# A change to a kernel

A Trainium2 kernel in Tile. Each change is traced through the code before it is run; then its result is given, and at the end why.

## The inputs

From the reference program:

~~~python
D_MODEL = 1024
BATCH = 1
SEQ = 2048
DEPTH = 1
D_MIX = D_MODEL
D_SSM = D_MIX // 2
D_CONV = D_MIX - D_SSM
SSM_GROUP = 16
N_SSM_GROUPS = D_SSM // SSM_GROUP
SSM_STATE = 64
CONV_HEAD_DIM = 64
N_CONV_HEADS = D_CONV // CONV_HEAD_DIM
CONV_WIDTH = 3
D_IN_PROJ = D_SSM + 3 * D_CONV
D_FF = 4 * D_MODEL
RMS_EPS = 1e-6
DT_MIN = 1e-3
DT_MAX = 1e-1
kernel_name = "hymba_s5_shortconv_sandwich_block"
_first_inputs = setup_inputs
_narrow_inputs = setup_inputs
~~~

The reference program's inputs, by name, type and shape:

~~~text
x: float32 [1, 2048, 1024]
g_pre_mix: float32 [1, 1024]
w_in: float32 [1, 1024, 2048]
lam_re: float32 [1, 32, 64]
lam_im: float32 [1, 32, 64]
log_dt: float32 [1, 32]
b_re: float32 [1, 32, 64, 16]
b_im: float32 [1, 32, 64, 16]
c_re: float32 [1, 32, 16, 64]
c_im: float32 [1, 32, 16, 64]
d_skip: float32 [1, 32, 16]
w_glu: float32 [1, 512, 512]
conv_w: float32 [1, 3, 512]
g_ssm_out: float32 [1, 512]
g_conv_out: float32 [1, 512]
w_out: float32 [1, 1024, 1024]
g_post_mix: float32 [1, 1024]
g_pre_mlp: float32 [1, 1024]
w_up: float32 [1, 1024, 4096]
w_down: float32 [1, 4096, 1024]
g_post_mlp: float32 [1, 1024]
~~~

## The kernel

This version passes the check below.

~~~python
import math
from contextlib import ExitStack
import concourse.bass as bass
import concourse.tile as tile
from concourse import mybir
from concourse._compat import with_exitstack
from concourse.masks import make_identity
F32 = mybir.dt.float32
F32R = mybir.dt.float32r
BF16 = mybir.dt.bfloat16
I32 = mybir.dt.int32
AF = mybir.ActivationFunctionType
ALU = mybir.AluOpType
PSUM = bass.MemoryType.PSUM
DRAM = bass.MemoryType.DRAM
P = 128
D = 1024
L = 2048
DM = 512
NG = 32
NS = 64
GH = 16
DFF = 4096
EPS = 1e-6
TC = 8
NCH = L // TC
BLK = 512
HALF = 1024
CB = BLK // TC
MAGIC = 1.5 * 2.0**23
MAGIC14 = 1.5 * 2.0 ** (23 - 14)
LN2_HI = 0.693359375
LN2_LO = 0.693147180559945309417 - LN2_HI
EXP_C = [1.0 / math.factorial(k) for k in range(1, 8)]
SIN_C = [(-1.0) ** k / math.factorial(2 * k + 1) for k in range(1, 7)]
COS_C = [(-1.0) ** k / math.factorial(2 * k) for k in range(1, 8)]
INV2PI = 0.15915494309189533577
INV_C1 = round(INV2PI * 2**14) / 2.0**14
INV_C2 = round((INV2PI - INV_C1) * 2**26) / 2.0**26
INV_C3 = INV2PI - INV_C1 - INV_C2
TWO_PI_BELOW = 6.283185
GELU_A = 1.0 / 0.044715
GELU_S = 2.0 * math.sqrt(2.0 / math.pi) * 0.044715
@with_exitstack
def block_kernel(
    ctx: ExitStack,
    tc: tile.TileContext,
    x: bass.AP,
    xt: bass.AP,
    w_u: bass.AP,
    w_cv: bass.AP,
    w_glu: bass.AP,
    w_out: bass.AP,
    w_up: bass.AP,
    w_down: bass.AP,
    lam_re: bass.AP,
    lam_im: bass.AP,
    log_dt: bass.AP,
    b_re: bass.AP,
    b_im: bass.AP,
    c_re: bass.AP,
    c_im: bass.AP,
    d_skip: bass.AP,
    g_pre_mix: bass.AP,
    g_ssm: bass.AP,
    g_conv: bass.AP,
    conv_w: bass.AP,
    g_post_mix: bass.AP,
    g_pre_mlp: bass.AP,
    g_post_mlp: bass.AP,
    out: bass.AP,
):
    nc = tc.nc
    V, A, G, T = nc.vector, nc.scalar, nc.gpsimd, nc.tensor
    def mm3(ps, lhs, rhs, start, stop):
        (lh, ll), (rh, rl) = lhs, rhs
        T.matmul(ps, lh, rh, start=start, stop=False)
        T.matmul(ps, lh, rl, start=False, stop=False)
        T.matmul(ps, ll, rh, start=False, stop=stop)
    ctx.enter_context(tc.manual_schedule(engines={mybir.EngineType.PE, mybir.EngineType.Pool}))
    const = ctx.enter_context(tc.tile_pool(name="const", bufs=1))
    dram = ctx.enter_context(tc.tile_pool(name="dram", bufs=1, space=DRAM))
    ident = const.tile([P, P], F32, name="ident")
    make_identity(nc, ident)
    ones = const.tile([P, P], F32, name="ones")
    G.memset(ones, 1.0)
    nhalf = const.tile([P, 8], F32, name="nhalf")
    G.memset(nhalf, -0.5)
    gpm = const.tile([P, 8], F32, name="gpm")
    nc.sync.dma_start(out=gpm, in_=g_pre_mix)
    rho = const.tile([P, 16], F32, name="rho")
    s2 = const.tile([P, 16], F32, name="s2")
    ztail = const.tile([P, 4, 2], F32, name="ztail")
    G.memset(ztail, 0.0)
    u_d = [dram.tile([8, P, NCH], F32, name=f"u_d{q}") for q in range(4)]
    y_d = [dram.tile([8, P, NCH], F32, name=f"y_d{q}") for q in range(4)]
    yc_d = [dram.tile([P, L], F32, name=f"yc_d{i}") for i in range(4)]
    x1_d = [dram.tile([P, D], F32, name=f"x1_d{t}") for t in range(16)]
    def rstd(dst, src, n, inv, tmp):
        G.tensor_scalar(tmp[:, :n], src, inv, EPS, op0=ALU.mult, op1=ALU.add)
        G.tensor_tensor(dst, tmp[:, :n], nhalf[:, :n], op=ALU.pow)
    pa = ExitStack()
    pl = ExitStack()
    prm = pl.enter_context(tc.tile_pool(name="prm", bufs=1, reuse_waits="tile"))
    ssm = pl.enter_context(tc.tile_pool(name="ssm", bufs=1, reuse_waits="tile"))
    act = pa.enter_context(tc.tile_pool(name="act", bufs=1, side="right", reuse_waits="tile"))
    psA = pa.enter_context(tc.tile_pool(name="psA", bufs=1, space=PSUM))
    def ps_tile(tag, shape=(P, BLK)):
        return psA.tile(list(shape), F32, name=tag, bufs={"mm": 4, "S": 1, "Y": 1, "pr": 2}[tag])
    def wrk():
        return act.tile([P, BLK], F32, name="wrk", bufs=6)
    def raw_tile():
        return act.tile([P, BLK], F32, name="raw", bufs=6)
    xt_v = xt.rearrange("(k p) t -> p k t", p=P)
    xb = {}
    rb = act.tile([P, 4, BLK], F32, name="rb", bufs=1)
    sqa = {}
    def load_x_k(blk, k, sums):
        raw = raw_tile()
        nc.sync.dma_start(out=raw, in_=xt_v[:, k, blk * BLK:(blk + 1) * BLK])
        h = act.tile([P, BLK], F32R, name="xh", bufs=16)
        l = act.tile([P, BLK], F32R, name="xl", bufs=16)
        A.activation(h, raw, AF.Copy, scale=gpm[:, k:k + 1])
        V.scalar_tensor_tensor(l, raw, gpm[:, k:k + 1], h.bitcast(F32), op0=ALU.mult, op1=ALU.subtract)
        xb.setdefault(blk, {})[k] = (h, l)
        if sums:
            sum_x_k(blk, k, raw)
        return raw
    def sum_x_k(blk, k, raw):
        if k == 0:
            sqa[blk] = wrk()
            A.activation(sqa[blk], raw, AF.Square)
        else:
            s = wrk()
            A.activation(s, raw, AF.Square)
            V.tensor_tensor(sqa[blk], sqa[blk], s, op=ALU.add)
    def split(dst_h, dst_l, raw, eng):
        A.activation(dst_h, raw, AF.Copy)
        eng.tensor_tensor(dst_l, raw, dst_h.bitcast(F32), op=ALU.subtract)
    def load_w(src, eng):
        raw = raw_tile()
        nc.sync.dma_start(out=raw, in_=src)
        h = act.tile([P, DM], F32R, name="wh", bufs=8)
        l = act.tile([P, DM], F32R, name="wl", bufs=8)
        split(h, l, raw, eng)
        return h, l
    def load_cv(ct):
        a, b = (load_w(w_cv[ct][:, j, :], V) for j in range(2))
        return [(w[0][:, P * k:P * k + P], w[1][:, P * k:P * k + P]) for w in (a, b) for k in range(4)]
    def proj(ps, w, blk):
        for k in range(8):
            mm3(ps, w[k], xb[blk][k], k == 0, k == 7)
    pss = {}
    def rho_ss(blk):
        p = ps_tile("pr", (P, 4))
        for t in range(4):
            T.matmul(p[:, t:t + 1], sqa[blk][:, t * P:(t + 1) * P], ones[:, 0:1], start=True, stop=True)
        tmp = act.tile([P, 4], F32, name="rtmp", bufs=2)
        V.tensor_scalar(tmp, p, 1.0 / D, EPS, op0=ALU.mult, op1=ALU.add)
        G.tensor_tensor(rho[:, 4 * blk:4 * blk + 4], tmp, nhalf[:, :4], op=ALU.pow)
    def rho_bc(blk):
        p = ps_tile("pr")
        for t in range(4):
            dg = act.tile([P, P], F32, name="dg", bufs=2)
            G.tensor_scalar(dg, ident, rho[:, 4 * blk + t:4 * blk + t + 1], 1.0, op0=ALU.mult, op1=ALU.mult)
            T.matmul(p[:, t * P:(t + 1) * P], ones, dg, start=True, stop=True)
        A.activation(rb[:, blk, :], p, AF.Copy)
    def u_out(q, blk, ps):
        ut = wrk().rearrange("p (s c) -> p s c", s=8)
        V.tensor_tensor(ut, ps.rearrange("p (c s) -> p s c", s=8),
                        rb[:, blk, :].rearrange("p (c s) -> p s c", s=8), op=ALU.mult)
        nc.sync.dma_start(out=u_d[q][:, :, blk * CB:(blk + 1) * CB].rearrange("s p c -> p s c"), in_=ut)
    def t16(name, n=16):
        return prm.tile([P, n], F32, name=name)
    _tmp = [0]
    def tmp16():
        _tmp[0] += 1
        return prm.tile([P, 16], F32, name="ptmp", bufs=10)
    def vexp(dst, src, scale=1.0):
        xs = tmp16()
        V.tensor_scalar(xs, src, scale, 88.7, op0=ALU.mult, op1=ALU.min)
        V.tensor_scalar(xs, xs, -88.0, None, op0=ALU.max)
        k = tmp16()
        V.tensor_scalar(k, xs, 1.0 / math.log(2.0), MAGIC, op0=ALU.mult, op1=ALU.add)
        V.tensor_scalar(k, k, MAGIC, 127.0, op0=ALU.subtract, op1=ALU.min)
        r = tmp16()
        V.scalar_tensor_tensor(r, k, -LN2_HI, xs, op0=ALU.mult, op1=ALU.add)
        V.scalar_tensor_tensor(r, k, -LN2_LO, r, op0=ALU.mult, op1=ALU.add)
        q = tmp16()
        V.tensor_scalar(q, r, EXP_C[6], None, op0=ALU.mult)
        for i in range(5, -1, -1):
            V.scalar_tensor_tensor(q, q, EXP_C[i], r, op0=ALU.add, op1=ALU.mult)
        ki = prm.tile([P, 16], I32, name="ki", bufs=2)
        V.tensor_scalar(ki, k, 127.0, float(2**23), op0=ALU.add, op1=ALU.mult)
        V.scalar_tensor_tensor(dst, q, 1.0, ki.bitcast(F32), op0=ALU.add, op1=ALU.mult)
    pm = {}
    def ssm_params():
        ld = lambda ap, n: cl(ap, n)
        def cl(ap, name, shape=(P, 16)):
            t = prm.tile(list(shape), F32, name=name)
            nc.sync.dma_start(out=t, in_=ap)
            return t
        lr = cl(lam_re, "lr")
        li = cl(lam_im, "li")
        ldt = cl(log_dt, "ldt")
        Br = cl(b_re, "br", (P, 16, GH))
        Bi = cl(b_im, "bi", (P, 16, GH))
        Cr = cl(c_re, "cr", (P, 16, GH))
        Ci = cl(c_im, "ci", (P, 16, GH))
        dsk = cl(d_skip, "dsk", (GH, NG))
        dt = t16("dt")
        vexp(dt, ldt)
        lrdt = t16("lrdt")
        V.tensor_tensor(lrdt, lr, dt, op=ALU.mult)
        w = t16("w")
        V.tensor_tensor(w, li, dt, op=ALU.mult)
        mag = t16("mag")
        vexp(mag, lrdt)
        r8 = t16("r8")
        vexp(r8, lrdt, 8.0)
        wh = t16("whi")
        V.tensor_scalar(wh.bitcast(I32), w.bitcast(I32), -4096, None, op0=ALU.bitwise_and)
        wl = t16("wlo")
        V.tensor_tensor(wl, w, wh, op=ALU.subtract)
        t1 = t16("t1")
        V.tensor_scalar(t1, wh, INV_C1, None, op0=ALU.mult)
        n1 = tmp16()
        V.tensor_scalar(n1, t1, MAGIC, MAGIC, op0=ALU.add, op1=ALU.subtract)
        f1 = t16("f1")
        V.tensor_tensor(f1, t1, n1, op=ALU.subtract)
        e = t16("e")
        V.tensor_scalar(e, w, INV_C3, None, op0=ALU.mult)
        V.scalar_tensor_tensor(e, wl, INV_C2, e, op0=ALU.mult, op1=ALU.add)
        V.scalar_tensor_tensor(e, wh, INV_C2, e, op0=ALU.mult, op1=ALU.add)
        V.scalar_tensor_tensor(e, wl, INV_C1, e, op0=ALU.mult, op1=ALU.add)
        al = t16("al")
        n2 = tmp16()
        V.tensor_tensor(al, f1, e, op=ALU.add)
        V.tensor_scalar(n2, al, MAGIC, MAGIC, op0=ALU.add, op1=ALU.subtract)
        V.tensor_tensor(f1, f1, n2, op=ALU.subtract)
        V.tensor_tensor(al, f1, e, op=ALU.add)
        h = t16("h")
        V.tensor_scalar(h, al, math.pi, None, op0=ALU.mult)
        z = t16("z")
        V.tensor_tensor(z, h, h, op=ALU.mult)
        sp = tmp16()
        V.tensor_scalar(sp, z, SIN_C[5], None, op0=ALU.mult)
        for i in range(4, -1, -1):
            V.scalar_tensor_tensor(sp, sp, SIN_C[i], z, op0=ALU.add, op1=ALU.mult)
        sh = t16("sh")
        V.scalar_tensor_tensor(sh, sp, 1.0, h, op0=ALU.add, op1=ALU.mult)
        cp = tmp16()
        V.tensor_scalar(cp, z, COS_C[6], None, op0=ALU.mult)
        for i in range(5, -1, -1):
            V.scalar_tensor_tensor(cp, cp, COS_C[i], z, op0=ALU.add, op1=ALU.mult)
        sn = t16("sn")
        V.scalar_tensor_tensor(sn, cp, 1.0, sh, op0=ALU.add, op1=ALU.mult)
        V.tensor_scalar(sn, sn, 2.0, None, op0=ALU.mult)
        cs = t16("cs")
        V.tensor_tensor(cs, sh, sh, op=ALU.mult)
        V.tensor_scalar(cs, cs, -2.0, 1.0, op0=ALU.mult, op1=ALU.add)
        pr = prm.tile([P, 16, 9], F32, name="powr")
        pi = prm.tile([P, 16, 9], F32, name="powi")
        V.memset(pr[:, :, 0:1], 1.0)
        V.memset(pi[:, :, 0:1], 0.0)
        V.tensor_tensor(pr[:, :, 1], mag, cs, op=ALU.mult)
        V.tensor_tensor(pi[:, :, 1], mag, sn, op=ALU.mult)
        for m in (1, 2, 4):
            n = m
            ar = pr[:, :, m:m + 1].to_broadcast([P, 16, n])
            ai = pi[:, :, m:m + 1].to_broadcast([P, 16, n])
            src_r, src_i = pr[:, :, 1:1 + n], pi[:, :, 1:1 + n]
            ta = prm.tile([P, 16, 4], F32, name="ta")
            tb = prm.tile([P, 16, 4], F32, name="tb")
            V.tensor_tensor(ta[:, :, :n], src_r, ar, op=ALU.mult)
            V.tensor_tensor(tb[:, :, :n], src_i, ai, op=ALU.mult)
            V.tensor_tensor(pr[:, :, 1 + m:1 + m + n], ta[:, :, :n], tb[:, :, :n], op=ALU.subtract)
            ta = prm.tile([P, 16, 4], F32, name="ta")
            tb = prm.tile([P, 16, 4], F32, name="tb")
            V.tensor_tensor(ta[:, :, :n], src_r, ai, op=ALU.mult)
            V.tensor_tensor(tb[:, :, :n], src_i, ar, op=ALU.mult)
            V.tensor_tensor(pi[:, :, 1 + m:1 + m + n], ta[:, :, :n], tb[:, :, :n], op=ALU.add)
        den = t16("den")
        d2 = tmp16()
        V.tensor_tensor(den, lr, lr, op=ALU.mult)
        V.tensor_tensor(d2, li, li, op=ALU.mult)
        V.tensor_tensor(den, den, d2, op=ALU.add)
        V.reciprocal(den, den)
        nr = t16("nr")
        V.tensor_scalar(nr, pr[:, :, 1], 1.0, None, op0=ALU.subtract)
        ni = pi[:, :, 1]
        cr_ = t16("coefr")
        ci_ = t16("coefi")
        ta_ = tmp16()
        tb_ = tmp16()
        V.tensor_tensor(ta_, nr, lr, op=ALU.mult)
        V.tensor_tensor(tb_, ni, li, op=ALU.mult)
        V.tensor_tensor(ta_, ta_, tb_, op=ALU.add)
        V.tensor_tensor(cr_, ta_, den, op=ALU.mult)
        tc_ = tmp16()
        td_ = tmp16()
        V.tensor_tensor(tc_, ni, lr, op=ALU.mult)
        V.tensor_tensor(td_, nr, li, op=ALU.mult)
        V.tensor_tensor(tc_, tc_, td_, op=ALU.subtract)
        V.tensor_tensor(ci_, tc_, den, op=ALU.mult)
        Bbr = prm.tile([P, 16, GH], F32, name="bbr")
        Bbi = prm.tile([P, 16, GH], F32, name="bbi")
        crb = cr_.unsqueeze(2).to_broadcast([P, 16, GH])
        cib = ci_.unsqueeze(2).to_broadcast([P, 16, GH])
        tA = ssm.tile([P, 16, GH], F32, name="tA", tag="big", bufs=7)
        tB = ssm.tile([P, 16, GH], F32, name="tB", tag="big", bufs=7)
        G.tensor_tensor(tA, Br, crb, op=ALU.mult)
        G.tensor_tensor(tB, Bi, cib, op=ALU.mult)
        G.tensor_tensor(Bbr, tA, tB, op=ALU.subtract)
        G.tensor_tensor(tA, Bi, crb, op=ALU.mult)
        G.tensor_tensor(tB, Br, cib, op=ALU.mult)
        G.tensor_tensor(Bbi, tA, tB, op=ALU.add)
        yield
        wr = prm.tile([P, 16, 8], F32, name="pwr")
        wi = prm.tile([P, 16, 8], F32, name="pwi")
        for s in range(8):
            G.tensor_copy(wr[:, :, s], pr[:, :, 7 - s])
            G.tensor_copy(wi[:, :, s], pi[:, :, 7 - s])
        pn = prm.tile([P, 16, 9], F32, name="pown")
        G.tensor_scalar(pn, pr, -1.0, 0.0, op0=ALU.mult, op1=ALU.add)
        fpad = []
        for i in range(4):
            fpad.append([prm.tile([P, 2, 9, GH], F32, name=f"F{i}{r}") for r in range(2)])
            for t in fpad[-1]:
                G.memset(t, 0.0)
        q1 = t16("q1")
        q2 = t16("q2")
        f8 = tmp16()
        n8 = tmp16()
        V.tensor_scalar(f8, f1, 8.0, None, op0=ALU.mult)
        V.tensor_scalar(n8, f8, MAGIC, MAGIC, op0=ALU.add, op1=ALU.subtract)
        V.tensor_tensor(f8, f8, n8, op=ALU.subtract)
        V.tensor_scalar(q1, f8, MAGIC14, MAGIC14, op0=ALU.add, op1=ALU.subtract)
        V.tensor_tensor(q2, f8, q1, op=ALU.subtract)
        V.scalar_tensor_tensor(q2, e, 8.0, q2, op0=ALU.mult, op1=ALU.add)
        io = prm.tile([P, 32], F32, name="iota")
        G.iota(io[:, 0:16], pattern=[[1, 16]], base=0, channel_multiplier=0,
               allow_small_or_imprecise_dtypes=True)
        G.iota(io[:, 16:32], pattern=[[16, 16]], base=0, channel_multiplier=0,
               allow_small_or_imprecise_dtypes=True)
        iob = io.unsqueeze(1).to_broadcast([P, 16, 32])
        ang = ssm.tile([P, 16, 32], F32, name="ang", tag="big", bufs=7)
        ang2 = ssm.tile([P, 16, 32], F32, name="ang2", tag="big", bufs=7)
        ang3 = ssm.tile([P, 16, 32], F32, name="ang3", tag="big", bufs=7)
        V.tensor_tensor(ang, iob, q1.unsqueeze(2).to_broadcast([P, 16, 32]), op=ALU.mult)
        V.tensor_tensor(ang2, iob, q2.unsqueeze(2).to_broadcast([P, 16, 32]), op=ALU.mult)
        V.tensor_tensor(ang3, ang, ang2, op=ALU.add)
        V.tensor_scalar(ang3, ang3, MAGIC, MAGIC, op0=ALU.add, op1=ALU.subtract)
        V.tensor_tensor(ang, ang, ang3, op=ALU.subtract)
        V.tensor_tensor(ang, ang, ang2, op=ALU.add)
        V.tensor_scalar(ang, ang, 0.5, -0.5, op0=ALU.min, op1=ALU.max)
        rs_ = prm.tile([P, 16, 32], F32, name="rots")
        rc_ = prm.tile([P, 16, 32], F32, name="rotc")
        A.activation(rs_, ang, AF.Sin, scale=TWO_PI_BELOW)
        A.activation(ang2, ang, AF.Abs)
        hpi = prm.tile([P, 1], F32, name="hpi")
        G.memset(hpi, math.pi / 2)
        A.activation(rc_, ang2, AF.Sin, scale=-TWO_PI_BELOW, bias=hpi)
        toep = []
        for i in range(2):
            t = prm.tile([P, 4, P], F32, name=f"toep{i}")
            G.memset(t, 0.0)
            toep.append(t)
        pm.update(r8=r8, Bbr=Bbr, Bbi=Bbi, Cr=Cr, Ci=Ci, dsk=dsk, wr=wr, wi=wi, pr=pr, pi=pi,
                  pn=pn, F=fpad, rs=rs_, rc=rc_, toep=toep)
    def cmul(eng, dst, ar, ai, br, bi, shape, tag, an=None, parts=((0, P),)):
        def tmp():
            return ssm.tile(list(shape), F32, name=tag, bufs=2)
        a, b = tmp(), tmp()
        eng.tensor_tensor(a, ar, br, op=ALU.mult)
        eng.tensor_tensor(b, ai, bi, op=ALU.mult)
        for i, (p0, p1) in enumerate(parts):
            eng.tensor_tensor(dst(0, i), a[p0:p1], b[p0:p1], op=ALU.subtract)
        a, b = tmp(), tmp()
        eng.tensor_tensor(a, ar if an is None else an, bi, op=ALU.mult)
        eng.tensor_tensor(b, ai, br, op=ALU.mult)
        for i, (p0, p1) in enumerate(parts):
            eng.tensor_tensor(dst(1, i), a[p0:p1], b[p0:p1], op=ALU.add if an is None else ALU.subtract)
    Wt, Ft, Ut, Tp, Xs, rot = {}, {}, {}, {}, {}, {}
    Gt = {}
    def prep_v(j):
        sh = [P, 8, GH]
        g = [ssm.tile(sh, F32, name=f"G{i}", bufs=2) for i in range(2)]
        cmul(G, lambda r, i: g[r],
             pm["wr"][:, j, :].unsqueeze(2).to_broadcast(sh),
             pm["wi"][:, j, :].unsqueeze(2).to_broadcast(sh),
             pm["Bbr"][:, j, :].unsqueeze(1).to_broadcast(sh),
             pm["Bbi"][:, j, :].unsqueeze(1).to_broadcast(sh), sh, "gtmp")
        Gt[j] = g
        sh = [P, 9, GH]
        f = pm["F"][j % 4]
        bc = lambda t: t[:, j, :].unsqueeze(2).to_broadcast(sh)
        cmul(G, lambda r, a: f[r][64 * a:64 * a + 64, a, :, :], bc(pm["pr"]), bc(pm["pi"]),
             pm["Cr"][:, j, :].unsqueeze(1).to_broadcast(sh),
             pm["Ci"][:, j, :].unsqueeze(1).to_broadcast(sh), sh, "ftmp", an=bc(pm["pn"]),
             parts=((0, 64), (64, P)))
        Ft[j] = f
    def prep_pe(p):
        for j in (2 * p, 2 * p + 1):
            pt = ps_tile("pr", (P, 2, P))
            for r in range(2):
                T.transpose(pt[:, r, :], Gt[j][r].rearrange("p s h -> p (s h)"), ident)
            W = ssm.tile([P, 2, P], F32, name="W", bufs=4)
            A.activation(W, pt, AF.Copy)
            Wt[j] = W
        pk = ps_tile("pr", (P, 4, P))
        for g in range(4):
            j, a = 2 * p + g // 2, g % 2
            for r, b in enumerate(("Bbr", "Bbi")):
                T.matmul(pk[:GH, g, :], pm[b][:, j, :], Ft[j][r][:, a, 0:8, :].rearrange("p k h -> p (k h)"),
                         start=r == 0, stop=r == 1)
        Ksb = ssm.tile([GH, 4, P], F32, name="Ksb", bufs=1)
        A.activation(Ksb, pk[:GH], AF.Copy)
        for g in range(4):
            V.scalar_tensor_tensor(Ksb[:, g, 0:GH], ident[:GH, :GH], pm["dsk"][:, 4 * p + g:4 * p + g + 1],
                                   Ksb[:, g, 0:GH], op0=ALU.mult, op1=ALU.add)
        toep = pm["toep"][p % 2]
        for s in range(8):
            nc.sync.dma_start(out=toep[16 * s:16 * s + 16, :, 16 * s:], in_=Ksb[:, :, 0:P - 16 * s])
        Tp[p] = toep
    def load_u(p):
        U = ssm.tile([P, 4, NCH], F32, name="U", bufs=2)
        q, g0 = p // 2, 4 * (p % 2)
        uv = u_d[q].rearrange("s (g h) c -> g s h c", h=GH)
        for g in range(4):
            nc.sync.dma_start(out=U[:, g, :], in_=uv[g0 + g])
        Ut[p] = U
    def rotation(j):
        sh = [P, 16, 16]
        t = [ssm.tile(sh, F32, name=f"rot{i}", bufs=2) for i in range(2)]
        lo = lambda n: pm[n][:, j, 0:16].unsqueeze(1).to_broadcast(sh)
        hi = lambda n: pm[n][:, j, 16:32].unsqueeze(2).to_broadcast(sh)
        cmul(G, lambda r, i: t[r], hi("rc"), hi("rs"), lo("rc"), lo("rs"), sh, "rtmp_")
        rot[j] = t
    def big():
        return ssm.tile([P, 2, NCH], F32, name="big", bufs=7)
    def ssm_s(j):
        U, W = Ut[j // 2], Wt[j]
        S = ps_tile("S", (P, 2, NCH))
        for r in range(2):
            for a in range(2):
                T.matmul(S[64 * a:64 * a + 64, r, :], W[:, r, 64 * a:64 * a + 64],
                         U[:, 2 * (j % 2) + a, :], start=True, stop=True)
        cs, sn = (t.rearrange("p a b -> p (a b)").unsqueeze(1).to_broadcast([P, 2, NCH]) for t in rot[j])
        tC, tS = big(), big()
        V.tensor_tensor(tC, S, cs, op=ALU.mult)
        V.tensor_tensor(tS, S, sn, op=ALU.mult)
        zi = big()
        V.tensor_tensor(zi[:, 0, :], tC[:, 0, :], tS[:, 1, :], op=ALU.add)
        V.tensor_tensor(zi[:, 1, :], tC[:, 1, :], tS[:, 0, :], op=ALU.subtract)
        zs = big()
        for r in range(2):
            V.tensor_tensor_scan(zs[:, r, :], pm["r8"][:, j:j + 1].to_broadcast([P, NCH]),
                                 zi[:, r, :], 0.0, op0=ALU.mult, op1=ALU.add)
        tC, tS = big(), big()
        V.tensor_tensor(tC, zs, cs, op=ALU.mult)
        V.tensor_tensor(tS, zs, sn, op=ALU.mult)
        X = big()
        V.tensor_tensor(X[:, 0, :], tC[:, 0, :], tS[:, 1, :], op=ALU.subtract)
        V.tensor_tensor(X[:, 1, :], tS[:, 0, :], tC[:, 1, :], op=ALU.add)
        Xs[j] = X
    def ssm_y(j):
        U, toep, X = Ut[j // 2], Tp[j // 2], Xs[j]
        Y = ps_tile("Y", (P, 2, NCH))
        for a in range(2):
            g = 2 * (j % 2) + a
            T.matmul(Y[:, a, :], toep[:, g, :], U[:, g, :], start=True, stop=False)
            for r in range(2):
                T.matmul(Y[:, a, 1:], Ft[j][r][:, a, 1:9, :].rearrange("p k h -> p (k h)"),
                         X[:, r, 0:NCH - 1], start=False, stop=r == 1)
        s = big()
        A.activation(s, Y, AF.Square)
        V.scalar_tensor_tensor(s, s, GELU_A, Y, op0=ALU.add, op1=ALU.mult)
        A.activation(s, s, AF.Sigmoid, scale=GELU_S)
        V.tensor_tensor(s, Y, s, op=ALU.mult)
        q, g0 = j // 4, 2 * (j % 4)
        yv = y_d[q].rearrange("s (g h) c -> g s h c", h=GH)
        for a in range(2):
            nc.sync.dma_start(out=yv[g0 + a], in_=s[:, a, :])
    wu = []
    for k in range(8):
        raw = load_x_k(2, k, False)
        wu.append(load_w(w_u[k * P:(k + 1) * P, :], V if k % 2 else G))
        sum_x_k(2, k, raw)
    def u_block(blk, kmajor, tags, hooks=()):
        pss = [ps_tile(t) for t in tags]
        wq = lambda k, q: tuple(w[:, q * P:(q + 1) * P] for w in wu[k])
        if kmajor:
            for k in range(8):
                for q in range(4):
                    mm3(pss[q], wq(k, q), xb[blk][k], k == 0, k == 7)
            for q in range(4):
                u_out(q, blk, pss[q])
        else:
            for q in range(4):
                for k in range(8):
                    mm3(pss[q], wq(k, q), xb[blk][k], k == 0, k == 7)
                if q < len(hooks):
                    hooks[q]()
                u_out(q, blk, pss[q])
    mm4 = ["mm"] * 4
    for k in range(8):
        load_x_k(3, k, True)
    ps2 = [ps_tile("mm") for _ in range(4)]
    for k in range(8):
        for q in range(4):
            mm3(ps2[q], tuple(w[:, q * P:(q + 1) * P] for w in wu[k]), xb[2][k], k == 0, k == 7)
    rho_ss(2)
    ps3 = [ps_tile("S"), ps_tile("Y"), ps_tile("mm"), ps_tile("mm")]
    def u3(q):
        for k in range(8):
            mm3(ps3[q], tuple(w[:, q * P:(q + 1) * P] for w in wu[k]), xb[3][k], k == 0, k == 7)
    u3(0)
    rho_bc(2)
    rho_ss(3)
    for q in range(4):
        u_out(q, 2, ps2[q])
    for k in range(8):
        load_x_k(0, k, True)
    u3(1)
    rho_bc(3)
    u_out(0, 3, ps3[0])
    u_out(1, 3, ps3[1])
    for q in range(2, 4):
        u3(q)
        u_out(q, 3, ps3[q])
    params = ssm_params()
    next(params)
    cw = const.tile([P, 3, 4], F32, name="cw")
    nc.sync.dma_start(out=cw, in_=conv_w)
    for k in range(8):
        load_x_k(1, k, True)
    rho_ss(0)
    def hook_b0():
        rho_bc(0)
        rho_ss(1)
    u_block(0, False, mm4, [hook_b0, lambda: rho_bc(1)])
    next(params, None)
    prep_v(0)
    prep_v(1)
    cvw = {}
    chunk = {}
    def load_chunk(n):
        i = n % 4
        for g, t in enumerate((i, 8 + i, 4 + i)):
            cvw[n, g] = load_cv(t)
    u_block(1, True, mm4)
    load_chunk(0)
    prep_pe(0)
    load_u(0)
    rotation(0)
    prep_v(2)
    prep_v(3)
    rotation(1)
    pb = ExitStack()
    sb = {}
    def open_left():
        sb["L"] = pb.enter_context(tc.tile_pool(name="sbl", bufs=1, reuse_waits="tile"))
    def open_right():
        sb["R"] = pb.enter_context(tc.tile_pool(name="sbr", bufs=1, side="right", reuse_waits="tile"))
    def c8():
        return sb["L"].tile([P, 4, 512], F32R, name="c8", bufs=4)
    def b8(dt=F32R):
        return sb["R"].tile([P, 4, 512], dt, name="b8", bufs=14)
    def h2(dt=F32R):
        return sb["L"].tile([P, 512], dt, name="h2", bufs=8)
    def s2k():
        return sb["L"].tile([P, 512], F32, name="s2k", bufs=10)
    def r4():
        return sb["R"].tile([P, D], F32, name="r4", bufs=4)
    def small(name, n, bufs=2):
        return sb["R"].tile([P, n], F32, name=name, bufs=bufs)
    def split2(h, l, src, eng):
        raw = s2k()
        nc.sync.dma_start(out=raw, in_=src)
        split(h, l, raw, eng)
    yr, yhl, mh, mc, sqs = {}, {}, {}, {}, {}
    def yprep(blk):
        if blk % 2 == 1:
            a, b = c8(), c8()
            hl = [(a[:, q, :], b[:, q, :]) for q in range(4)]
        else:
            hl = [(h2(), h2()) for q in range(4)]
        if blk % 2:
            rs = [t[:, 512 * j:512 * j + 512] for t in (r4(), r4()) for j in range(2)]
        else:
            rs = [s2k() for _ in range(4)]
        for q in range(4):
            r = rs[q].rearrange("p (s c) -> p s c", s=8)
            nc.sync.dma_start(out=r, in_=y_d[q][:, :, blk * CB:(blk + 1) * CB].rearrange("s p c -> p s c"))
            nat = lambda t: t.rearrange("p (c s) -> p s c", s=8)
            h, l = hl[q]
            A.activation(nat(h), r, AF.Copy)
            V.tensor_tensor(nat(l), r, nat(h.bitcast(F32)), op=ALU.subtract)
            yr[blk, q] = r
        yhl[blk] = hl
    events = {}
    for j in range(16):
        g = 1 + round(2.6 * j)
        events.setdefault(g, []).append(("S", j))
        events.setdefault(g + 3, []).insert(0, ("Y", j))
        if j % 2 == 0 and j:
            events.setdefault(max(0, g - 4), []).append(("P", j // 2))
    def hook(g):
        for kind, j in events.get(g, ()):
            if kind == "P":
                prep_pe(j)
                load_u(j)
            elif kind == "S":
                ssm_s(j)
                if j + 2 < 16:
                    rotation(j + 2)
                    if j % 2 == 0 and j + 4 < 16:
                        pass
            else:
                ssm_y(j)
                if j + 4 < 16:
                    prep_v(j + 4)
    g = 0
    for n in range(8):
        hf, i = divmod(n, 4)
        for b in range(2):
            blk = 2 * hf + b
            if g == 45:
                pl.close()
                open_left()
                yprep(0)
                gluh, glul = c8(), c8()
                for k in range(4):
                    split2(gluh[:, k, :], glul[:, k, :], w_glu[k * P:(k + 1) * P, :], V)
            r2 = act.tile([P, BLK], F32, name="r2", bufs=2)
            A.activation(r2, rb[:, blk, :], AF.Square)
            ps = ps_tile("mm")
            proj(ps, cvw[n, 0], blk)
            hp = wrk()
            V.tensor_tensor(hp, ps, r2, op=ALU.mult)
            hook(g)
            ps = ps_tile("mm")
            proj(ps, cvw[n, 1], blk)
            zz = act.tile([P, BLK + 2], F32, name="zz", bufs=2)
            G.tensor_copy(zz[:, 0:2], ztail[:, i, :])
            V.tensor_tensor(zz[:, 2:], ps, hp, op=ALU.mult)
            G.tensor_copy(ztail[:, i, :], zz[:, BLK:BLK + 2])
            c = wrk()
            A.activation(c, zz[:, 2:], AF.Copy, scale=cw[:, 2, i:i + 1])
            V.scalar_tensor_tensor(c, zz[:, 1:BLK + 1], cw[:, 1, i:i + 1], c, op0=ALU.mult, op1=ALU.add)
            V.scalar_tensor_tensor(c, zz[:, 0:BLK], cw[:, 0, i:i + 1], c, op0=ALU.mult, op1=ALU.add)
            hook(g + 1)
            ps = ps_tile("mm")
            proj(ps, cvw[n, 2], blk)
            yt = wrk()
            V.tensor_tensor(yt, ps, c, op=ALU.mult)
            nc.sync.dma_start(out=yc_d[i][:, blk * BLK:(blk + 1) * BLK], in_=yt)
            hook(g + 2)
            g += 3
            if b == 0 and n + 1 < 8:
                load_chunk(n + 1)
            if n == 3:
                for k in range(8):
                    load_x_k(2 + b, k, False)
    pa.close()
    open_right()
    psB = pb.enter_context(tc.tile_pool(name="psB", bufs=1, space=PSUM))
    def pst(tag, shape=(P, BLK)):
        return psB.tile(list(shape), F32, name=tag, bufs={"A": 4, "B": 2, "C": 2}[tag])
    gss = small("gss", 4, 1)
    gcv = small("gcv", 4, 1)
    gml = small("gml", 8, 1)
    nc.sync.dma_start(out=gss, in_=g_ssm)
    nc.sync.dma_start(out=gcv, in_=g_conv)
    nc.sync.dma_start(out=gml, in_=g_pre_mlp)
    def sumsq(blk, br, i, src, eng):
        if i == 0:
            sqs[blk, br] = s2k()
            A.activation(sqs[blk, br], src, AF.Square)
        else:
            t = s2k()
            A.activation(t, src, AF.Square)
            eng.tensor_tensor(sqs[blk, br], sqs[blk, br], t, op=ALU.add)
    def cprep(blk):
        h, l = b8(), b8()
        mc[blk] = (h, l)
        for i in range(4):
            yc = s2k()
            nc.sync.dma_start(out=yc, in_=yc_d[i][:, blk * BLK:(blk + 1) * BLK])
            A.activation(h[:, i, :], yc, AF.Copy, scale=gcv[:, i:i + 1])
            V.scalar_tensor_tensor(l[:, i, :], yc, gcv[:, i:i + 1], h[:, i, :].bitcast(F32),
                                   op0=ALU.mult, op1=ALU.subtract)
            sumsq(blk, 1, i, yc, V)
    def glu(blk):
        h, l = b8(), b8()
        mh[blk] = (h, l)
        for m in range(4):
            ps = pst("B")
            for k in range(4):
                mm3(ps, (gluh[:, k, m * P:(m + 1) * P], glul[:, k, m * P:(m + 1) * P]),
                    yhl[blk][k], k == 0, k == 3)
            sg = s2k()
            A.activation(sg, ps, AF.Sigmoid)
            V.tensor_tensor(sg.rearrange("p (c s) -> p c s", s=8),
                            yr[blk, m].rearrange("p s c -> p c s"),
                            sg.rearrange("p (c s) -> p c s", s=8), op=ALU.mult)
            A.activation(h[:, m, :], sg, AF.Copy, scale=gss[:, m:m + 1])
            V.scalar_tensor_tensor(l[:, m, :], sg, gss[:, m:m + 1], h[:, m, :].bitcast(F32),
                                   op0=ALU.mult, op1=ALU.subtract)
            sumsq(blk, 0, m, sg, G)
            for _ in range(2):
                next(wo_steps, None)
    wo = []
    def load_wo():
        for h in range(2):
            for k in range(4 * h, 4 * h + 4):
                wo.append(b8())
            for dh in range(2):
                for k in range(4 * h, 4 * h + 4):
                    t = wo[k]
                    split2(t[:, 2 * dh, :], t[:, 2 * dh + 1, :],
                           w_out[k * P:(k + 1) * P, dh * 512:dh * 512 + 512], V)
                    yield
    rrs = {}
    def norms(blk):
        pq = pst("C", (P, 8))
        for br in range(2):
            for t in range(4):
                c = 4 * br + t
                T.matmul(pq[:, c:c + 1], sqs[blk, br][:, t * P:(t + 1) * P], ones[:, 0:1], start=True, stop=True)
        rr = small("rr", 8)
        tmp = small("rt", 8)
        sr = small("sr", 8)
        V.tensor_copy(sr, pq)
        rh = rho[:, 4 * blk:4 * blk + 4]
        for _ in range(2):
            V.tensor_tensor(sr[:, 4:8], sr[:, 4:8], rh, op=ALU.mult)
        rstd(rr, sr, 8, 1.0 / DM, tmp)
        V.tensor_tensor(rr[:, 4:8], rr[:, 4:8], rh, op=ALU.mult)
        rrs[blk] = rr
    def junk():
        return sb["R"].tile([P, D], BF16, name="junk", bufs=1)
    def wout(blk):
        for t in range(4):
            tt = 4 * blk + t
            xx = r4()
            nc.sync.dma_start(out=xx, in_=x[tt * P:(tt + 1) * P, :])
            o = r4()
            for br, m in ((0, mh[blk]), (1, mc[blk])):
                for dh in range(2):
                    sl = slice(dh * 512, dh * 512 + 512)
                    ps = pst("A")
                    for k in range(4):
                        w = wo[4 * br + k]
                        mm3(ps, tuple(z[:, k, t * P:(t + 1) * P] for z in m),
                            (w[:, 2 * dh, :], w[:, 2 * dh + 1, :]), k == 0, k == 3)
                    if t == 0 and br == 0 and dh == 0:
                        norms(blk)
                    rr = rrs[blk]
                    if br == 0:
                        A.activation(o[:, sl], ps, AF.Copy, scale=rr[:, t:t + 1])
                    else:
                        if blk == 3 and t < 2 or t == 2 and not dh:
                            step(2)
                        V.scalar_tensor_tensor(o[:, sl], ps, rr[:, 4 + t:5 + t], o[:, sl],
                                               op0=ALU.mult, op1=ALU.add)
            s1 = small("s1", 4)
            A.activation(junk(), o, AF.Square, accum_out=s1[:, 0:1])
            rstd(s1[:, 1:2], s1[:, 0:1], 1, 1.0 / D, s1[:, 2:3])
            V.scalar_tensor_tensor(o, o, s1[:, 1:2], gpo, op0=ALU.mult, op1=ALU.mult)
            G.tensor_tensor(xx, xx, o, op=ALU.add)
            nc.sync.dma_start(out=x1_d[tt], in_=xx)
            s3 = small("s3", 4)
            A.activation(junk(), xx, AF.Square, accum_out=s3[:, 0:1])
            V.tensor_scalar(s3[:, 1:2], s3[:, 0:1], 1.0 / D, EPS, op0=ALU.mult, op1=ALU.add)
            V.reciprocal(s2[:, tt:tt + 1], s3[:, 1:2])
    hx = {}
    pending = []
    def step(n=1):
        for _ in range(n):
            if not pending:
                return
            head = pending[0]
            if not head["xs"]:
                load_h(head)
            k = head["k"]
            trans_h(head, k)
            if k == 0 and len(pending) > 1 and not pending[1]["xs"]:
                load_h(pending[1])
            head["k"] += 1
            if head["k"] == 4:
                pending.pop(0)
    def prep_h(blk, kh):
        return dict(blk=blk, kh=kh, k=0, xs=[])
    def load_h(d):
        for t in range(4):
            xx = s2k()
            nc.sync.dma_start(out=xx, in_=x1_d[4 * d["blk"] + t][:, d["kh"] * 512:d["kh"] * 512 + 512])
            d["xs"].append(xx)
    def trans_h(d, k):
        blk, kh, xs = d["blk"], d["kh"], d["xs"]
        if k == 0:
            d["hl"] = (c8(), c8()) if blk % 2 == 0 else (b8(), b8())
        hh, hl = d["hl"]
        pt = pst("C")
        for t in range(4):
            T.transpose(pt[:, t * P:(t + 1) * P], xs[t][:, k * P:(k + 1) * P], ident)
        gk = gml[:, 4 * kh + k:4 * kh + k + 1]
        A.activation(hh[:, k, :], pt, AF.Copy, scale=gk)
        V.scalar_tensor_tensor(hl[:, k, :], pt, gk, hh[:, k, :].bitcast(F32), op0=ALU.mult, op1=ALU.subtract)
        hx[blk, 4 * kh + k] = (hh[:, k, :], hl[:, k, :])
    cprep(0)
    yprep(1)
    gpo = sb["R"].tile([P, D], F32, name="gp", bufs=1)
    nc.sync.dma_start(out=gpo, in_=g_post_mix.partition_broadcast(P))
    wo_steps = load_wo()
    glu(0)
    glu(1)
    for _ in wo_steps:
        pass
    yprep(2)
    wout(0)
    glu(2)
    cprep(1)
    yprep(3)
    wout(1)
    glu(3)
    cprep(2)
    wout(2)
    cprep(3)
    def load_wm(src, eng=G):
        t = b8()
        for j in range(2):
            split2(t[:, 2 * j, :], t[:, 2 * j + 1, :], src[:, j * 512:j * 512 + 512], eng)
        return t
    upw = {}
    def load_up(f, eng=G):
        for i in range(2):
            ct = 2 * (f % NF) + i
            upw[f, i] = load_wm(w_up[ct].rearrange("p a b -> p (a b)"), eng)
    NF = DFF // 256
    pending += [prep_h(0, 0), prep_h(0, 1), prep_h(1, 0), prep_h(1, 1)]
    load_h(pending[0])
    load_up(0, V)
    wout(3)
    gpl = sb["R"].tile([P, D], F32, name="gp", bufs=1)
    nc.sync.dma_start(out=gpl, in_=g_post_mlp.partition_broadcast(P))
    hid = {}
    def up(f, b, blk):
        for i in range(2):
            w = upw[f, i]
            ps = pst("B")
            for k in range(8):
                sl = slice((k % 4) * P, (k % 4) * P + P)
                mm3(ps, (w[:, 2 * (k // 4), sl], w[:, 2 * (k // 4) + 1, sl]), hx[blk, k], k == 0, k == 7)
            r = s2k()
            A.activation(r, ps, AF.Relu)
            s = s2k()
            V.tensor_tensor(s, ps, r, op=ALU.mult)
            h, l = h2(), h2()
            split(h, l, s, V)
            hid[b, i] = (h, l)
            yield
    def down(t, f, dn, acc):
        b, tl = divmod(t, 4)
        for dh in range(2):
            sl = slice(dh * 512, dh * 512 + 512)
            ps = pst("A")
            for i in range(2):
                h, l = hid[b, i]
                tsl = slice(tl * P, tl * P + P)
                mm3(ps, (h[:, tsl], l[:, tsl]), (dn[i][:, 2 * dh, :], dn[i][:, 2 * dh + 1, :]), i == 0, i == 1)
            step()
            if f == 0:
                A.activation(acc[t][:, sl], ps, AF.Copy)
            else:
                V.tensor_tensor(acc[t][:, sl], ps, acc[t][:, sl], op=ALU.add)
    def finish(tt, a, last):
        xx = r4()
        nc.sync.dma_start(out=xx, in_=x1_d[tt])
        s1 = small("f1", 8)
        A.activation(junk(), a, AF.Square, accum_out=s1[:, 0:1])
        sc = s2[:, tt:tt + 1]
        V.tensor_tensor(s1[:, 1:2], s1[:, 0:1], sc, op=ALU.mult)
        V.tensor_tensor(s1[:, 1:2], s1[:, 1:2], sc, op=ALU.mult)
        rstd(s1[:, 2:3], s1[:, 1:2], 1, 1.0 / D, s1[:, 3:4])
        V.tensor_tensor(s1[:, 4:5], s1[:, 2:3], sc, op=ALU.mult)
        for c in range(2) if last else (slice(0, D),):
            sl = slice(c * 512, c * 512 + 512) if last else c
            V.scalar_tensor_tensor(a[:, sl], a[:, sl], s1[:, 4:5], gpl[:, sl], op0=ALU.mult, op1=ALU.mult)
            (V if last and c else G).tensor_tensor(xx[:, sl], xx[:, sl], a[:, sl], op=ALU.add)
            nc.sync.dma_start(out=out[tt * P:(tt + 1) * P, sl], in_=xx[:, sl])
    for hf in range(2):
        acc2 = [b8(F32) for _ in range(4)]
        acc = [a.rearrange("p a b -> p (a b)")[:, D * j:D * j + D] for a in acc2 for j in range(2)]
        dn = {}
        def pre(f):
            dn[f] = [load_wm(w_down[(2 * f + i) * P:(2 * f + i + 1) * P, :]) for i in range(2)]
        def ups(f, b):
            for _ in up(hf * NF + f, b, 2 * hf + b):
                pass
        def downs(f, ts):
            for t in ts:
                down(t, f, dn[f], acc)
                if f == NF - 1:
                    finish(8 * hf + t, acc[t], hf == 1)
        for f in range(NF):
            if f == 0 and hf == 0:
                pre(f)
                ups(f, 0)
                step(4)
                downs(f, range(4))
                ups(f, 1)
                load_up(1)
                downs(f, range(4, 8))
            elif f == NF - 2 and hf == 1:
                pre(f)
                ups(f, 0)
                ups(f, 1)
                load_up(hf * NF + f + 1)
                downs(f, range(4))
                pre(f + 1)
                ups(f + 1, 0)
                downs(f, range(4, 8))
                downs(f + 1, range(3))
                ups(f + 1, 1)
                downs(f + 1, range(3, 8))
            elif f < NF - 1 or hf == 0:
                pre(f)
                ups(f, 0)
                ups(f, 1)
                if f == NF - 1:
                    pending += [prep_h(2 + b, kh) for b in range(2) for kh in range(2)]
                load_up(hf * NF + f + 1)
                downs(f, range(8))
    pb.close()
_ORDER = ["x", "xt", "w_u", "w_cv", "w_glu", "w_out", "w_up", "w_down", "lam_re", "lam_im", "log_dt", "b_re", "b_im",
          "c_re", "c_im", "d_skip", "g_pre_mix", "g_ssm", "g_conv", "conv_w", "g_post_mix", "g_pre_mlp",
          "g_post_mlp"]
def _layout(inputs):
    import numpy as np
    v = {k: np.asarray(a)[0] for k, a in inputs.items()}
    ap = lambda a: a.reshape(16, 2, NS, *a.shape[2:]).transpose(1, 2, 0, *range(3, a.ndim + 1)).reshape(P, 16, *a.shape[2:])
    col = lambda a, n: a.reshape(n, P).T
    coltile = lambda w: w.reshape(8, P, -1, P).transpose(2, 1, 0, 3)
    o = {
        "x": v["x"],
        "xt": v["x"].T,
        "w_u": v["w_in"][:, :DM],
        "w_cv": coltile(v["w_in"][:, DM:]).reshape(12, P, 2, DM),
        "w_glu": v["w_glu"],
        "w_out": v["w_out"],
        "w_up": coltile(v["w_up"]).reshape(32, P, 2, DM),
        "w_down": v["w_down"],
        "lam_re": ap(v["lam_re"]),
        "lam_im": ap(v["lam_im"]),
        "log_dt": ap(np.broadcast_to(v["log_dt"][:, None], (NG, NS))),
        "b_re": ap(v["b_re"]),
        "b_im": ap(v["b_im"]),
        "c_re": ap(v["c_re"].transpose(0, 2, 1)),
        "c_im": ap(v["c_im"].transpose(0, 2, 1)),
        "d_skip": v["d_skip"].T,
        "g_pre_mix": col(v["g_pre_mix"], 8),
        "g_ssm": col(v["g_ssm_out"], 4),
        "g_conv": col(v["g_conv_out"], 4),
        "conv_w": v["conv_w"].reshape(3, 4, P).transpose(2, 0, 1),
        "g_post_mix": v["g_post_mix"],
        "g_pre_mlp": col(v["g_pre_mlp"], 8),
        "g_post_mlp": v["g_post_mlp"],
    }
    return {k: np.ascontiguousarray(a) for k, a in o.items()}
def kernel(**inputs):
    import concourse.bacc as _bacc
    from concourse.bass_utils import run_bass_kernel_spmd as _run
    nc = _bacc.Bacc("TRN2", target_bir_lowering=False, num_devices=1)
    laid = _layout(inputs)
    arrays, args = {}, []
    for name in _ORDER:
        a = laid[name]
        arrays[f"in_{name}_dram"] = a
        args.append(nc.dram_tensor(f"in_{name}_dram", a.shape, mybir.dt.from_np(a.dtype), kind="ExternalInput").ap())
    args.append(nc.dram_tensor("out_dram", (L, D), F32, kind="ExternalOutput").ap())
    with tile.TileContext(nc) as tc:
        block_kernel(tc, *args)
    r = _run(nc, [arrays], core_ids=[0])
    return r.results[0]["out_dram"].reshape(1, L, D)
~~~

## The check

Each version is built for the chip and then run in the instruction-level simulator with its race detector on. The run must end, and the outputs must be finite and agree with the reference within bounds. A version can fail by a data race, a semaphore race, a deadlock, NaN or inf, wrong values, a read of memory that it has not written, or a refusal by the build. The simulator fills memory that was never written with NaN and refuses most reads of bytes that still belong to an earlier tile. Tile gives a tile its slot at its first write; tiles of one tag take their slots in the order in which the code first writes them, while other ready work may be reordered; a deadlock over slots is found when the kernel is built.

## Change 1, to the kernel above

~~~diff
--- before.py
+++ after.py
@@ -401,13 +401,13 @@
              parts=((0, 64), (64, P)))
         Ft[j] = f
     def prep_pe(p):
-        for j in (2 * p, 2 * p + 1):
-            pt = ps_tile("pr", (P, 2, P))
-            for r in range(2):
-                T.transpose(pt[:, r, :], Gt[j][r].rearrange("p s h -> p (s h)"), ident)
-            W = ssm.tile([P, 2, P], F32, name="W", bufs=4)
-            A.activation(W, pt, AF.Copy)
-            Wt[j] = W
+        pt = ps_tile("pr", (P, 4, P))
+        W = ssm.tile([P, 4, P], F32, name="W", bufs=2)
+        for i in range(4):
+            T.transpose(pt[:, i, :], Gt[2 * p + i // 2][i % 2].rearrange("p s h -> p (s h)"), ident)
+        A.activation(W, pt, AF.Copy)
+        for i in range(2):
+            Wt[2 * p + i] = W[:, 2 * i:2 * i + 2, :]
         pk = ps_tile("pr", (P, 4, P))
         for g in range(4):
             j, a = 2 * p + g // 2, g % 2
@@ -667,21 +667,23 @@
     open_right()
     psB = pb.enter_context(tc.tile_pool(name="psB", bufs=1, space=PSUM))
     def pst(tag, shape=(P, BLK)):
-        return psB.tile(list(shape), F32, name=tag, bufs={"A": 4, "B": 2, "C": 2}[tag])
+        return psB.tile(list(shape), F32, name=tag, bufs={"A": 4, "B": 3, "C": 1}[tag])
     gss = small("gss", 4, 1)
     gcv = small("gcv", 4, 1)
     gml = small("gml", 8, 1)
     nc.sync.dma_start(out=gss, in_=g_ssm)
     nc.sync.dma_start(out=gcv, in_=g_conv)
     nc.sync.dma_start(out=gml, in_=g_pre_mlp)
-    def sumsq(blk, br, i, src, eng):
+    def sumsq(blk, br, i, src):
+        t = s2k()
+        if br:
+            A.activation(t, src, AF.Square)
+        else:
+            G.tensor_tensor(t, src, src, op=ALU.mult)
         if i == 0:
-            sqs[blk, br] = s2k()
-            A.activation(sqs[blk, br], src, AF.Square)
+            sqs[blk, br] = t
         else:
-            t = s2k()
-            A.activation(t, src, AF.Square)
-            eng.tensor_tensor(sqs[blk, br], sqs[blk, br], t, op=ALU.add)
+            (V if br else G).tensor_tensor(sqs[blk, br], sqs[blk, br], t, op=ALU.add)
     def cprep(blk):
         h, l = b8(), b8()
         mc[blk] = (h, l)
@@ -691,7 +693,7 @@
             A.activation(h[:, i, :], yc, AF.Copy, scale=gcv[:, i:i + 1])
             V.scalar_tensor_tensor(l[:, i, :], yc, gcv[:, i:i + 1], h[:, i, :].bitcast(F32),
                                    op0=ALU.mult, op1=ALU.subtract)
-            sumsq(blk, 1, i, yc, V)
+            sumsq(blk, 1, i, yc)
     def glu(blk):
         h, l = b8(), b8()
         mh[blk] = (h, l)
@@ -708,7 +710,7 @@
             A.activation(h[:, m, :], sg, AF.Copy, scale=gss[:, m:m + 1])
             V.scalar_tensor_tensor(l[:, m, :], sg, gss[:, m:m + 1], h[:, m, :].bitcast(F32),
                                    op0=ALU.mult, op1=ALU.subtract)
-            sumsq(blk, 0, m, sg, G)
+            sumsq(blk, 0, m, sg)
             for _ in range(2):
                 next(wo_steps, None)
     wo = []
@@ -723,22 +725,23 @@
                            w_out[k * P:(k + 1) * P, dh * 512:dh * 512 + 512], V)
                     yield
     rrs = {}
-    def norms(blk):
-        pq = pst("C", (P, 8))
-        for br in range(2):
-            for t in range(4):
-                c = 4 * br + t
-                T.matmul(pq[:, c:c + 1], sqs[blk, br][:, t * P:(t + 1) * P], ones[:, 0:1], start=True, stop=True)
-        rr = small("rr", 8)
-        tmp = small("rt", 8)
-        sr = small("sr", 8)
-        V.tensor_copy(sr, pq)
+    def norms(blk, br):
+        pq = pst("C", (P, 4))
+        for t in range(4):
+            T.matmul(pq[:, t:t + 1], sqs[blk, br][:, t * P:(t + 1) * P], ones[:, 0:1], start=True, stop=True)
+        rr = small(f"rr{br}", 4)
+        sr = small("sr", 4)
         rh = rho[:, 4 * blk:4 * blk + 4]
-        for _ in range(2):
-            V.tensor_tensor(sr[:, 4:8], sr[:, 4:8], rh, op=ALU.mult)
-        rstd(rr, sr, 8, 1.0 / DM, tmp)
-        V.tensor_tensor(rr[:, 4:8], rr[:, 4:8], rh, op=ALU.mult)
-        rrs[blk] = rr
+        if br:
+            V.tensor_tensor(sr, pq, rh, op=ALU.mult)
+            V.tensor_tensor(sr, sr, rh, op=ALU.mult)
+            V.tensor_scalar(sr, sr, 1.0 / DM, EPS, op0=ALU.mult, op1=ALU.add)
+        else:
+            V.tensor_scalar(sr, pq, 1.0 / DM, EPS, op0=ALU.mult, op1=ALU.add)
+        G.tensor_tensor(rr, sr, nhalf[:, :4], op=ALU.pow)
+        if br:
+            V.tensor_tensor(rr, rr, rh, op=ALU.mult)
+        rrs[blk, br] = rr
     def junk():
         return sb["R"].tile([P, D], BF16, name="junk", bufs=1)
     def wout(blk):
@@ -755,15 +758,15 @@
                         w = wo[4 * br + k]
                         mm3(ps, tuple(z[:, k, t * P:(t + 1) * P] for z in m),
                             (w[:, 2 * dh, :], w[:, 2 * dh + 1, :]), k == 0, k == 3)
-                    if t == 0 and br == 0 and dh == 0:
-                        norms(blk)
-                    rr = rrs[blk]
+                    if t == 0 and dh == 0:
+                        norms(blk, br)
+                    rr = rrs[blk, br]
                     if br == 0:
                         A.activation(o[:, sl], ps, AF.Copy, scale=rr[:, t:t + 1])
                     else:
                         if blk == 3 and t < 2 or t == 2 and not dh:
                             step(2)
-                        V.scalar_tensor_tensor(o[:, sl], ps, rr[:, 4 + t:5 + t], o[:, sl],
+                        V.scalar_tensor_tensor(o[:, sl], ps, rr[:, t:t + 1], o[:, sl],
                                                op0=ALU.mult, op1=ALU.add)
             s1 = small("s1", 4)
             A.activation(junk(), o, AF.Square, accum_out=s1[:, 0:1])
~~~

### Trace

Step 1. The hunks, in order.
- `prep_pe`: two `pr` tiles of (P, 2, P) become one of (P, 4, P). Tag `W` goes from 4 slots of [P, 2, P] to 2 of [P, 4, P], and `Wt[j]` becomes a view.
- `pst`: tag `B` goes from 2 to 3 banks and tag `C` from 2 to 1.
- `sumsq`: branch 0 squares on Pool instead of ScalarE. The first square goes through `t`, tag `s2k`. Both call sites drop the engine argument.
- `norms`: split by `br`, with a (P, 4) `C` tile, tags `rr0`/`rr1`, `sr` of 4 columns, and no `rt`.
- `wout`: calls `norms(blk, br)` at `t == 0 and dh == 0` of each branch and indexes `rr[:, t:t + 1]`.

Step 2. Does the merged `pt` fit, and do its parts disturb each other? 4 x 128 x 4 bytes = 2048 bytes, exactly one bank. Each transpose writes its own 128 columns and accumulates onto nothing. By the Trainium skill's PSUM page, a flag clear touches bits and not data, so the earlier quarters survive. Quarter i holds `Gt[2p + i // 2][i % 2]`, so i = 0, 1 are re, im of j = 2p and i = 2, 3 are those of 2p+1. `W[:, 2 * i:2 * i + 2, :]` matches that, and `ssm_s` reads `W[:, r, 64 * a:64 * a + 64]` inside the view.

Step 3. Can the two `W` slots block PE? `W` of p = 2 reuses p = 0's slot, last read by `ssm_s(1)`. S1 stands at g = 1 + round(2.6) = 4. P2 stands at 1 + round(10.4) - 4 = 7. At the end, P7 is at 1 + round(36.4) - 4 = 33, and its predecessor's reader S11 is at 1 + round(28.6) = 30. The release precedes the need each time. Byte count is unchanged.

Step 4. Are both `Gt` entries present when all four transposes run? P2 at g = 7 needs `prep_v(4)` (at Y0, g = 4) and `prep_v(5)` (at Y1, g = 7). Y1 is put at the head of that list by `insert(0, ...)`, so it precedes P2. The reads have a writer.

Step 5. `sumsq` on Pool: `G.tensor_tensor(t, src, src, op=ALU.mult)` has `src = sg`, an SBUF `s2k` tile. Pool touches no PSUM here. For i = 0, `t` becomes the running sum; for i = 1..3 it is added in. Values are the same sums of squares, and slots are taken in the same number.

Step 6. `norms` values. Branch 1: `pq*rh`, then `*rh`, then `/DM + EPS`, then pow -0.5, then `*rh`. That is the former chain on columns 4:8. Branch 0 has the former chain without `rh`. VectorE reads one PSUM operand per instruction, which the PSUM page allows. `rr` is written in branch 0 at t = 0, dh = 0, before the first `o` write, and in branch 1 likewise. Columns t = 0..3 fit the width of 4. The new operands are sound.

Step 7. Bank total of `psB`: 4 + 3 + 1 = 8, which fits. The open matter is the single `C` bank. Its users are `pq` and `pt` in `trans_h`. Can PE, held to code order by `tc.manual_schedule(engines={PE, Pool})`, wait on a `C` release that itself needs later PE work? For `pq` the release is a VectorE read into `sr`, whose older slots are freed by Pool's pow. Nothing there needs later PE work.

Step 8. For `pt`, the release needs both `A.activation(hh[:, k, :], pt, ...)` and the VectorE write of `hl`. Those need slots for `hh` and `hl`: `(c8(), c8()) if blk % 2 == 0 else (b8(), b8())`. The steps in `wout(3)` run as follows. `pending` is (0,0), (0,1), (1,0), (1,1).
- t = 0, br = 1: dh = 0 gives k = 0, 1 and dh = 1 gives k = 2, 3 of (0,0).
- t = 1, br = 1: the four k of (0,1).
- t = 2, br = 1, dh = 0: `step(2)` gives k = 0 and k = 1 of (1,0).

The first eight use `c8`, which has 4 slots. Its earlier holders, `gluh`, `glul` and the odd `yprep` pairs, were last read in `glu(3)` or before it, earlier on PE. Those eight pass one after another through the single bank.

Step 9. The pair for (1,0) has blk = 1, so it takes two `b8` tiles. `b8` has 14 slots. Live at that point:
- `wo`: 8 tiles, read through t = 3 of `wout(3)`.
- `mh[3]`: 2 and `mc[3]`: 2, also read through t = 3.
- `load_up(0, V)`, called before `wout(3)`: one `b8` for each of i = 0, 1, giving 2, first read by `ups(0, 0)` after `wout(3)`.

The sum is 8 + 2 + 2 + 2 = 14. All are full, and all were first written earlier in code order. The new pair would be the fifteenth and sixteenth tiles.

Step 10. When is the first of the 14 freed? `wo[0..3]` and `mh[3]` have their last reads at t = 3, br = 0, dh = 1. `wo[4..7]` and `mc[3]` come later still, and the `upw` tiles after that. Every one of these matmuls stands on PE behind `step(2)` at t = 2.

Step 11. Run PE at that `step(2)`. k = 0: four transposes fill the only `C` bank. Its evacuation into `hh`, `hl` has no `b8` slot and is held. k = 1: `pt = pst("C")` needs the `C` bank, still owned by k = 0's tile. PE stops at this transpose. The t = 2, dh = 1 and t = 3 matmuls that would free `b8` stand behind it. The cycle is: k = 1 transpose → `C` release → `hh`/`hl` write → `b8` release → t = 3 matmuls → k = 1 transpose.

Step 12. Does the count agree with the earlier version? With two `C` banks, k = 0 and k = 1 each take one, PE runs on through t = 3, six `b8` slots come free, and the held evacuations proceed. No other `pst("C")` comes in `wout(3)` after these two, since `step` is not called for t = 3. So exactly two banks were needed. ScalarE and VectorE may run other ready work around the held writes, but that frees no `b8` slot: all 14 depend on PE.

Step 13. Weighing. The `prep_pe`, `sumsq` and `norms` edits hold in values, slots and operand legality. The cut of `C` to one bank closes a wait cycle in `wout(3)` at t = 2, present on every schedule that keeps PE in code order. Slots are assigned at build, so the forecast is a deadlock reported there, before any value is computed. The remaining doubt is how strictly the manual schedule holds PE to code order.

Verdict before the run: it deadlocks (chance of passing: 4 in 100).

### Result

The version deadlocked.

~~~text
DeadlockException: Deadlock detected!
Tile gp_6522 (needed by I-6523, InstDMACopy from kernel.py::851) is waiting for a slot of tag 'gp' (without tag= or offset=, a tile's tag is its name) of pool 'sbr' (bufs=1); all of that tag's slots are held by gp_4619.
Tile s2k_6538 (needed by I-6539, InstDMACopy from kernel.py::580) is waiting for a slot of tag 's2k' (without tag= or offset=, a tile's tag is its name) of pool 'sbl' (bufs=10); all of that tag's slots are held by s2k_6297, s2k_6299, s2k_6301, s2k_6303, s2k_6407, s2k_6409, s2k_6411, s2k_6413, s2k_6529, s2k_6533.
Tile C_6415 (needed by I-6416, InstMatmult from kernel.py::811) is waiting for a slot of tag 'C' (without tag= or offset=, a tile's tag is its name) of pool 'psB' (bufs=1); all of that tag's slots are held by C_6400.
Tile b8_6398 (needed by I-6405, InstActivation from kernel.py::813) is waiting for a slot of tag 'b8' (without tag= or offset=, a tile's tag is its name) of pool 'sbr' (bufs=14); all of that tag's slots are held by b8_4643, b8_4644, b8_4645, b8_4646, b8_4764, b8_4765, b8_4766, b8_4767, b8_5635, b8_5636, b8_6058, b8_6059, b8_6095, b8_6104.
If the tiles on a line above must be live at the same time, raise bufs= for their tag or give some of them another tag.
  line 987, in kernel: with tile.TileContext(nc) as tc:
~~~

## Trying a fix

Step 11 found it: C_6415, the k = 1 transposes of (1, 0), waits on C_6400, whose evacuation awaits b8_6398 while 14 tiles hold `b8`. A repair must leave only one such tile before the t = 3 matmuls; halving `step(2)` at t = 2 keeps the bank split.

~~~diff
--- before.py
+++ after.py
@@ -766,5 +766,5 @@
                     else:
                         if blk == 3 and t < 2 or t == 2 and not dh:
-                            step(2)
+                            step(1 if t == 2 else 2)
                         V.scalar_tensor_tensor(o[:, sl], ps, rr[:, t:t + 1], o[:, sl],
                                                op0=ALU.mult, op1=ALU.add)
~~~

PE leaves one held transpose tile in the `C` bank and reaches the t = 3 matmuls, which release `b8` slots. Seven steps remain: four in `step(4)`, finishing (1,0) and starting (1,1), and three in the first `down` calls, before `ups(0, 1)`. `b8` then peaks at 14: `upw` 2, `hx` 4, `dn` 2, `acc2` 4, next `upw` 2. The waiting `s2k` inputs number eight of ten, as before. A second fault hidden behind the deadlock is the remaining risk. Chance of passing: 86 in 100.

The patched version passed the check.

The pass confirms that the cycle is gone and that no second fault stood behind it, though the patch was not run on a chip. It cures the fault and keeps `"C": 1`. It gives up one early transpose step beside `wout(3)`, made up later in the `down` calls. "A repair must leave only one such tile" is too strong: a second `C` bank would also let PE reach the t = 3 matmuls.

## Why change 1 failed

The deciding rule comes from the code: PE keeps code order under `tc.manual_schedule`, and a PSUM slot passes on only after its tile's reads. An evacuation whose destination waits on later PE work therefore keeps its bank, and PE may not need that bank before the work is done. Before the change, `"C": 2` protected `step(2)`, since k = 1 took the second bank.

On a chip. The build stops while the instructions are being ordered, so no program exists and nothing reaches a chip.

The trace in hindsight. Steps 9 to 11 decided it: the slot count, the single `C` bank and the releasing matmuls behind the k = 1 transpose agree with the message.

Step 12 is false in one number: "PE runs on through t = 3, six `b8` slots come free". Six (`wo[0..3]`, `mh[3]`) come free after branch 0 of t = 3. Through the end of t = 3 it is twelve, with `wo[4..7]` and `mc[3]` added. Two suffice for the held pair, so the conclusion stands.

The result settles step 13's doubt about how strictly PE keeps code order. The trace named no second fault, and the patched version passes with the rest of change 1 in place.

To carry over. When a change cuts a PSUM tag's bufs to 1 in a kernel that holds PE to code order, take each tile of that tag that PE writes and find the earlier tile whose slot it must now take. Check whether that earlier tile's evacuation needs destination slots, or anything else, that only PE work placed after the new write supplies.
